# A change to a kernel

A Trainium2 kernel in raw Bass. Each change is traced through the code before it is run; then its result is given, and at the end why.

## The inputs

From the reference program:

~~~python
D_MODEL = 1024
BATCH = 1
SEQ = 256
DEPTH = 1
HEAD_DIM = 64
QBLOCK = 128
EPS = 1e-5
SWA_HEADS = 8
SWA_KV_HEADS = 2
SWA_WINDOW = 128
DIFF_HEADS = 4
NSA_HEADS = 8
NSA_KV_HEADS = 2
CMP_BLOCK = 32
CMP_STRIDE = 16
CMP_HIDDEN = 256
SEL_BLOCK = 64
SEL_TOPN = 16
SEL_QCHUNK = 32
NSA_WINDOW = 512
BRANCH_WIDTH = 512
N_BRANCHES = 3
N_EXPERTS = 32
TOP_K = 4
D_EXPERT = D_MODEL
SWIGLU_LIMIT = 7.0
SWIGLU_ALPHA = 1.702
MOE_BLOCK = 128
A_Q = SWA_HEADS * HEAD_DIM
A_KV = SWA_KV_HEADS * HEAD_DIM
B_QK = DIFF_HEADS * 2 * HEAD_DIM
B_V = DIFF_HEADS * 2 * HEAD_DIM
C_Q = NSA_HEADS * HEAD_DIM
C_KV = NSA_KV_HEADS * HEAD_DIM
NSA_GATES = NSA_HEADS * 3
MERGE_GATES = N_BRANCHES * D_MODEL
IN_SPLITS = (A_Q, A_KV, A_KV, B_QK, B_QK, B_V, C_Q, C_KV, C_KV, C_KV, C_KV, C_KV, C_KV, NSA_GATES, MERGE_GATES)
IN_WIDTH = sum(IN_SPLITS)
DEPTH_2 = 2
GRID_W = 64
CTX_LEN = 256
N_MOD = 9
D_FF = 2816
NA_HEADS = 8
NA_HEAD_DIM = 64
NA_WIDTH = NA_HEADS * NA_HEAD_DIM
NA_KH = 8
NA_KW = 16
def setup_inputs(seed=0):
    out = dict(first_inputs(seed))
    for name, value in second_inputs(seed + 1).items():
        if name != "x":
            out[name + "_2"] = value
    return out
def setup_inputs(seed=0):
    import zlib
    import numpy as np
    out = dict(_drawn_inputs(seed))
    spreads = {}
    factors = {'b_in': 3.574,
     'sinks': 7.095,
     'diff_lambda': 5.343,
     'cmp_pos': 5.94,
     'cmp_b1': 8.0,
     'cmp_b2': 8.0,
     'router_b': 3.652,
     'exp_b1': 8.0,
     'exp_b2': 8.0,
     'mod_b_2': 3.183,
     'norm_g_2': 3.962,
     'na_rpb_2': 8.0,
     'final_g_2': 2.865}
    for name, (base, spread) in spreads.items():
        noise = np.random.default_rng([zlib.crc32(name.encode()), seed]).standard_normal(out[name].shape)
        drawn = base * np.exp(spread * noise) if base else spread * noise
        out[name] = jnp.asarray(drawn.astype(out[name].dtype))
    for name, factor in factors.items():
        out[name] = (out[name] * factor).astype(out[name].dtype)
    return out
~~~

## The kernel

This version passes the check below. Parts that the changes do not touch are left out, as marked.

~~~python
from contextlib import ExitStack
import numpy as np
import concourse.bass as bass
from concourse import mybir
ALU = mybir.AluOpType
ACT = mybir.ActivationFunctionType
F32 = mybir.dt.float32
F32R = mybir.dt.float32r
BF16 = mybir.dt.bfloat16
I32 = mybir.dt.int32
AX_X = mybir.AxisListType.X
P = 128
D = 1024
T = 256
DC = D // P
TB = T // P
EPS1, EPS2 = 1e-5, 1e-6
# ... lines 18 to 25 left out
N_MOD = 9
# ... lines 27 to 36 left out
RING2, HIGHS = 8, 4
FFN_PASSES = ((0, 8), (8, 8), (16, 6))
FFNS = [(0, 0), (0, 1), (1, 0), (2, 0), (3, 0)]
CAP = 64
ROUNDS = -(-T // CAP)
PAIRS = N_EXPERTS // 2
# ... lines 43 to 66 left out
MODS = [(1, 0, g, 1) for g in range(6)] + [(2, layer, g, 2 if (layer, g) < (0, 5) else 1)
# ... lines 68 to 79 left out
PLACE_USES = [MOE_PLACES.count(q) for q in range(4)]
OVER_UNITS = ("gate0", "up0", "gate0_turn", "up0_turn", "down0", "result", "resultb")
OVER_PLACES = (0, 1, 2, 3, 0, 2, 1)
OVER_SLOTS, OVER_SIGNALS = 12, 9
OVER_AT = [0, 1, 2, 3, 4, 5, 6, 7, 16, 17, 18, 19]
MOE_USES = [PAIRS * PLACE_USES[q] + OVER_PLACES.count(q) for q in range(4)]
# ... lines 86 to 94 left out
class Plan:
# ... lines 96 to 101 left out
        self.place, self.landing, self.before = [], [], []
        self.since_mods = 0
        self.holder, self.times, self.places = {}, {}, RING1
        self.split_at, self.split_no = [], {}
# ... lines 106 to 115 left out
    def unit(self, name, n=1):
        self.units[name] = self.n_units
        self.n_units += n
# ... lines 119 to 124 left out
        before = self.n_mod_slots
# ... lines 126 to 148 left out
    def mod_slots(self, n):
        for _ in range(n):
            block_, layer, g, _ = MODS[self.n_mod_slots // 4]
# ... lines 152 to 156 left out
def make_plan():
# ... lines 158 to 209 left out
    p.moe_unit, p.moe_slot, p.moe_signals = p.n_units, len(p.stream), p.n_slot_signals
# ... lines 211 to 219 left out
    p.after_moe = p.n_units
    p.n_units = p.moe_unit + 4 * max(MOE_USES)
    p.unit("norm2")
    for e, (f, _) in enumerate(FFNS):
        if e >= 2:
            p.unit(f"norm{(7, 8, 10)[e - 2]}")
            p.since_mods = -2
        for ab in range(2):
            for n, (c0, nc_) in enumerate(FFN_PASSES):
                p.gemm(f"ffn{e}_{'ab'[ab]}{n}", "ffn_w13", f, DC, ab * FF + c0 * P, nc_ * P, 2,
                       mods_every=2, mods_end=len(MODS), split=True)
        if e < 2:
            p.unit(f"norm{4 + e}")
        p.gemm(f"ffn{e}_out", "ffn_w2", f, FC, 0, D, 2, mods_every=2, mods_end=len(MODS), split=True)
        assert e < 3 or p.n_mod_slots == 4 * len(MODS)
        if e == 1:
            p.gemm("even_qk", "even_w_in", 0, DC, 0, D, 2, split=True)
            p.gemm("even_vu", "even_w_in", 0, DC, D, D, 2, split=True)
            p.unit("norm6")
            p.gemm("even_ctx", "even_w_in", 0, DC, 512, D, 2, split=True)
# ... lines 240 to 249 left out
            p.gemm("even_out", "even_w_out", 0, DC, 0, D, 2)
        if e == 3:
            p.unit("norm9")
            for n in range(3):
                p.gemm(f"conv{n}", "conv_w_in", 0, DC, n * D, D, 2, split=True)
            p.gemm("conv_out", "conv_w_out", 0, DC, 0, D, 2)
# ... lines 256 to 269 left out
PLAN = make_plan()
U = PLAN.units
N_NORMS = 12
NORM_AFTER = {1: "w_out", 5: "ffn0_out", 7: "even_out", 8: "ffn2_out", 9: "ffn3_out", 10: "conv_out",
              11: "ffn4_out"}
ADDS = ["w_out", "ffn0_out", "ffn1_out", "even_out", "ffn2_out", "ffn3_out", "conv_out", "ffn4_out"]
NORM_SHIFT = {4: (0, 0, 1), 5: (0, 1, 0), 6: (0, 1, 1), 7: (0, 2, 0), 8: (1, 0, 0), 9: (1, 1, 0), 10: (1, 2, 0),
# ... lines 277 to 282 stand in the diff
    return sum(4 if in_parts(m) else m != 3 for m in range(n))
class Steps:
    def __init__(self, eng, sem):
        self.eng, self.sem, self.n, self.per_turn, self.turn, self.first = eng, sem, 0, 0, None, 0
# ... lines 287 to 291 left out
    def link(self, ins):
        self.done(ins)
        self.settle()
# ... lines 295 to 299 left out
def build(nc, ins, out):
    with ExitStack() as ctx:
# ... lines 302 to 304 left out
        def sem(name):
            if name not in sems:
                sems[name] = ctx.enter_context(nc.semaphore(name))
            return sems[name]
# ... lines 309 to 314 left out
        xT = sb("xT", [P, DC, T])
        hT_at = -(-nc.sbuf_base // 32) * 32
        hT = sb("hT", [P, DC, T])
        rstd = sb("rstd", [P, 2, T])
# ... lines 319 to 321 left out
        mod2 = sb("mod2", [P, 2, N_MOD, DC, 2])
        mod_sums = sb("mod_sums", [P, MOD_SUMS, D])
        stats = sb("stats", [P, 4, len(ATT), 4])
        small = sb("small", [P, 704])
# ... lines 326 to 330 left out
        def vec(name, *dims):
            at, width = VEC_AT[name]
            v = vecs[:, at:at + width]
            return v
# ... lines 335 to 337 left out
        ident, ones, before = const("ident"), const("ones"), const("before")
# ... lines 339 to 361 left out
        cT = area(0, DC, T)
# ... lines 363 to 390 left out
        h_nat_high, h_nat_low = rounded("h_nat_high", [P, TB, D]), rounded("h_nat_low", [P, TB, D])
        xg = rounded("xg", [P, DC, 2, 2 * CAP])
        hid = [rounded(f"hid{e}", [P, DC, 2, CAP]) for e in range(2)]
        sel = rounded("sel", [P, TB, 2, CAP])
# ... lines 395 to 399 left out
        w_high = sb_at("w_high", [P, HIGHS, SLOT], F32R, ring_at + 4 * RING2 * SLOT)
# ... lines 401 to 406 left out
        psum_full = sem("psum_full")
        psum_free = [sem(f"psum_free{i}") for i in range(4)]
        dve_steps = sem("dve_steps")
        def unit(u):
            return psum[:, u % 4, :]
        def open_unit(pe, u, turn=None, per_turn=0, free=None):
            n = u // 4
            if turn is not None:
                pe.wait_ge((free or psum_free)[u % 4], turn * (per_turn // 4) + n)
            elif n:
                pe.wait_ge((free or psum_free)[u % 4], n)
        def await_unit(eng, u, turn=None, per_turn=0, full=None):
            eng.wait_ge(full or psum_full, u + 1 if turn is None else turn * per_turn + (u + 1))
        def await_freed(eng, u, turn=None, per_turn=0, free=None):
            n = u // 4 + 1
            eng.wait_ge((free or psum_free)[u % 4], n if turn is None else turn * (per_turn // 4) + n)
        def await_slot(pe, s):
            pe.wait_ge(landed[PLAN.place[s]], 16 * PLAN.landing[s])
        def await_release(eng, s):
            kind, n = PLAN.released[s]
            eng.wait_ge({"slots": slots_used, "units": psum_full, "mods": sem("mod_slots_used")}[kind], n)
        def slot_ap(s, rows=2, cols=D):
            return ring[:, PLAN.place[s], 0:rows * cols].rearrange("p (k n) -> p k n", k=rows)
        def high_ap(m, cols):
# ... lines 431 to 439 stand in the diff
            return v.rearrange("p b (k n) -> p b k n", k=per_bank)
# ... lines 441 to 448 left out
        class Turn:
            def __init__(self, turn, experts, columns, full_base, free_base, signals, gathers, x):
# ... lines 451 to 453 left out
                self.full, self.used, self.free = (psum_full, slots_used, psum_free) if not x else \
# ... lines 455 to 462 left out
            def unit(self, name):
                return psum[:, self.place(name), :]
            def await_unit(self, eng, name):
                eng.wait_ge(self.full, self.full_base + (self.number(name) + 1))
            def await_freed(self, eng, name):
                eng.wait_ge(self.free[self.place(name)], self.free_base[self.place(name)] + (self.use(name) + 1))
            def open_unit(self, eng, name):
                eng.wait_ge(self.free[self.place(name)], self.free_base[self.place(name)] + self.use(name))
            def free_unit(self, ins_, name):
                ins_.then_inc(self.free[self.place(name)], 1)
# ... lines 473 to 487 left out
        def first_turn(i, experts=None):
            return Turn(i, experts or (i * 2, i * 2 + 1), i * 2, i * TURN_UNITS + PLAN.moe_unit,
                        [i * PLACE_USES[q] + PLAN.moe_unit // 4 for q in range(4)], PLAN.moe_signals, i, "")
# ... lines 491 to 516 left out
        def many(eng):
            eng.wait_ge(sem("count_ready"), 1)
            return eng.value_load(route_ints[0:1, 0:1], min_val=0, max_val=T)
# ... lines 520 to 523 left out
        def _(sp):
# ... lines 525 to 530 left out
            sp.dma_start(xT[:, :, :], ins["xT"].rearrange("(k p) t -> p k t", p=P)).then_inc(sem("x_landed"), 16)
# ... lines 532 to 539 left out
            with sp.If(many(sp) > CAP):
                sp.wait_ge(psum_full, PLAN.after_moe)
# ... lines 542 to 544 left out
            for part in range(H_PARTS):
                two = slice(2 * part, 2 * part + 2)
                sp.wait_ge(sem("y_parts"), part + 1)
                sp.dma_start(out.rearrange("(k p) t -> p k t", p=P)[:, two, :], hT[:, two, :]).then_inc(
# ... lines 549 to 551 left out
        def _(pool):
# ... lines 553 to 556 left out
            pool.wait_ge(sem("x_ready"), 7)
# ... lines 558 to 560 left out
        def _(act):
# ... lines 562 to 564 left out
            act.activation(cs[:, :], vec("c"), ACT.Silu).then_inc(sem("cond_ready"), 1)
            act.activation(cs2[:, :, :], vec("cond2").rearrange("p (k s) -> p k s", s=2), ACT.Silu).then_inc(
                sem("cond_ready"), 1)
            def norm(n, src, squares):
                if n in NORM_AFTER:
                    name = NORM_AFTER[n]
                    for part in range(4):
                        two = slice(2 * part, 2 * part + 2)
                        if part % 2 == 0:
                            act.wait_ge(sem("x_chunks"), 2 * ADDS.index(name) + part // 2 + 1)
                        else:
                            await_freed(act, U[name] + part // 2)
                        act.activation(squares[:, two, :], src[:, two, :], ACT.Square).then_inc(
                            sem("squares_ready"), 1)
                else:
                    act.activation(squares, src, ACT.Square).then_inc(sem("squares_ready"), 1)
                await_freed(act, U[f"norm{n}"])
                act.activation(rstd[:, 1, :], rstd[:, 0, :], ACT.Sqrt).then_inc(sem("root_ready"), 1)
# ... lines 583 to 589 left out
            for b in range(TB):
# ... lines 591 to 593 left out
                act.activation(small[:, 24 * b:24 * b + 24], unit(u)[:, 7 * P:7 * P + 24],
                               ACT.Sigmoid).then_inc(psum_free[u % 4], 1)
            def piece(name, z, dst):
# ... lines 597 to 601 left out
                last.then_inc(psum_free[u % 4], 1)
# ... lines 603 to 614 left out
            last.then_inc(psum_free[U["cmp_hidden"] % 4], 1)
# ... lines 616 to 625 left out
            def exps(s):
# ... lines 627 to 634 left out
                last.then_inc(psum_free[u % 4], 1)
                if kind == "swa":
                    act.activation(stats[:, 3, s, :], stats[:, 3, s, :], ACT.Exp).then_inc(sem("sink_exp"), 1)
            def turned(s):
# ... lines 639 to 642 left out
                act.activation(probsT[:, 0:n], unit(u)[:, 0:n], ACT.Copy).then_inc(psum_free[u % 4], 1)
# ... lines 644 to 656 left out
            act.activation(small[:, 400:408], small[:, 400:408], ACT.Sqrt).then_inc(sem("subln_root"), 1)
            for b in range(3):
                u = U["branch_turn"] + b
                await_unit(act, u)
                act.activation(oT[:, 4 * b:4 * b + 4, :], unit(u).rearrange("p (c t) -> p c t", c=4),
                               ACT.Copy).then_inc(psum_free[u % 4], 1)
            norm(1, xT[:, :, :], hT[:, :, :])
            act.wait_ge(sem("x_ready"), 1)
            act.dma_start(cT, ins["ctxT"].rearrange("(k p) t -> p k t", p=P)).then_inc(sem("ctx_landed"), 16)
# ... lines 666 to 683 left out
            act.activation(gateT[0:N_EXPERTS, :], unit(u)[0:N_EXPERTS, 0:T], ACT.Copy).then_inc(psum_free[u % 4], 1)
# ... lines 685 to 692 left out
            def high(c, *slots):
                for j in slots:
                    c.await_used(act, j - HIGHS)
                    c.await_slot(act, j)
                    act.activation(high_ap(j, D), slot_ap(PLAN.moe_slot + j), ACT.Copy).then_inc(
                        sem("expert_high_ready" + c.x), 1)
            def experts(c, last=False, over=False):
# ... lines 700 to 741 left out
                    gathered(half, c.unit(f"gather{half}"), c.x)
                if not last:
# ... lines 744 to 753 stand in the diff
                        act.wait_ge(full_x, r * ROUND_UNITS + (TURN_UNITS + half + 1))
                        gathered(half, psum[:, 2 + half, :], "_x")
# ... lines 756 to 758 left out
            for part in range(4):
                two = slice(2 * part, 2 * part + 2)
# ... lines 761 to 769 stand in the diff
                    m = highs[0]
                    s = PLAN.split_at[m]
                    cols = PLAN.stream[s][5]
                    if m < HIGHS:
                        await_release(act, moe_end - HIGHS + m)
                    else:
                        await_release(act, PLAN.split_at[m - HIGHS])
# ... lines 777 to 782 stand in the diff
                    if k % 2 == 0:
                        act.wait_ge(sem("h_whole"), H_PARTS * (n - 3) + k // 2 + 1)
                    last = act.activation(h_high[:, k, :], hT[:, k, :], ACT.Identity,
                                          bias=mod2[:, layer, 3 * which, k, t:t + 1])
                    if k % 2 == 1:
                        last.then_inc(sem("h_high_ready"), 1)
# ... lines 789 to 795 stand in the diff
                        await_unit(act, u)
# ... lines 797 to 802 stand in the diff
                    for half in range(2):
                        k = min(4, nc_ - 4 * half)
                        c = c0 + 4 * half
                        await_freed(act, U[name] + half)
                        act.activation(m_high[:, c:c + k, :], hm[:, c:c + k, :], ACT.Copy).then_inc(
                            sem("m_high_ready"), 1)
# ... lines 809 to 815 stand in the diff
                half, blk = r % 2, r // 2
                act.dma_start(rpb[64 * half:64 * half + 64, 8 * blk:8 * blk + 8, :],
                              ins["rpb"][:, :, (7 - r) * GRID_W:(7 - r + ROWS) * GRID_W]).then_inc(
                    sem("rpb_landed"), 16)
            def norm_ctx():
                act.wait_ge(sem("ctx_landed"), 16)
                norm(4, cT, hT[:, :, :])
                split_h(4)
            def norm_tokens():
                norm(5, xT[:, :, :], hT[:, :, :])
                split_h(5)
# ... lines 827 to 838 stand in the diff
            act.dma_start(pool_band, ins["pool_band"]).then_inc(sem("band_landed"), 16)
            norm(6, cT, hT[:, :, :])
            split_h(6)
            projected("even_ctx", (z2k[:, :, T:2 * T], 1.0), (z2v[:, :, T:2 * T], 1.0))
            for n in range(2):
                u = U["na_vturn"] + n
                await_unit(act, u)
                act.activation(vnat2[:, 2 * n:2 * n + 2, :], unit(u).rearrange("p (b c) -> p b c", b=2),
                               ACT.Copy).then_inc(psum_free[u % 4], 1)
            u = U["pool_map"]
            await_unit(act, u)
            act.activation(pool_mapped, unit(u).rearrange("p (b c) -> p b c", b=2), ACT.Copy).then_inc(
                psum_free[u % 4], 1)
            def na_exps(s):
# ... lines 853 to 859 left out
                last.then_inc(psum_free[u % 4], 1)
            def na_turned(s):
                u = U[f"na_turn{s}"]
                await_unit(act, u)
                act.activation(na_probsT, unit(u), ACT.Copy).then_inc(psum_free[u % 4], 1)
# ... lines 865 to 871 left out
            act.activation(cat[:, 0:4, :], unit(u).rearrange("p (c t) -> p c t", c=4), ACT.Copy).then_inc(
                psum_free[u % 4], 1)
            for n, e in ((7, 2), (8, 3)):
                norm(n, xT[:, :, :], hT[:, :, :])
                split_h(n)
                ffn(e)
            norm(9, xT[:, :, :], hT[:, :, :])
# ... lines 879 to 881 left out
            high_parts(ahead_of("conv2"))
            norm(10, xT[:, :, :], hT[:, :, :])
            split_h(10)
            ffn(4)
            norm(11, xT[:, :, :], hT[:, :, :])
        @block.tensor
        def _(pe):
            def gemm(name, k_chunks, n_chunks, operands, parts_ready=None, halves_last=False):
# ... lines 890 to 894 left out
                def products(k, js):
                    w = slot_ap(slots[k // 2], 2, n_chunks * P)
                    for j in js:
                        mm = pe.matmul(unit(u0 + j // 4)[:, (j % 4) * T:(j % 4 + 1) * T],
                                       w[:, k % 2, (c0 + j) * P:(c0 + j + 1) * P], rhs(k),
                                       start=(k == 0 and j % 2 == 0), stop=(k == k_chunks - 1),
                                       skip_group_check=True)
                        if k == k_chunks - 1 and (j % 4 == 3 or j == n - 1):
                            mm.then_inc(psum_full, 1)
                    if k % 2 == 1 and k != k_chunks - 1 and js[-1] == n - 1:
                        mm.then_inc(slots_used, 1)
                def await_parts(k):
                    if k % 2 == 0:
                        if parts_ready:
                            parts_ready(k)
                        await_slot(pe, slots[k // 2])
                together = k_chunks - 4 if halves_last else k_chunks
                for k in range(together):
                    await_parts(k)
                    products(k, range(n))
                for half in range(2):
                    for k in range(together, k_chunks):
                        if half == 0:
                            await_parts(k)
                        products(k, range(4 * half, 4 * half + 4))
            def split_gemm(name, k_chunks, n_chunks, high, low, parts_ready=None, halves_last=False):
                slots, u0 = PLAN.slots[name], U[name]
                def products(k, half):
                    s = slots[k // 2]
                    wh, wl = high_ap(PLAN.split_no[s], n_chunks * P), low_ap(s, n_chunks * P)
                    for j in range(4 * half, min(4 * half + 4, n_chunks)):
                        dst = unit(u0 + half)[:, (j % 4) * T:(j % 4 + 1) * T]
                        cols = slice(j * P, (j + 1) * P)
                        first, last = k == 0 and j % 2 == 0, k == k_chunks - 1
                        pe.matmul(dst, wh[:, k % 2, cols], high[:, k, :], start=first, stop=False,
                                  skip_group_check=True)
                        pe.matmul(dst, wh[:, k % 2, cols], low[:, k, :], start=False, stop=False,
                                  skip_group_check=True)
                        mm = pe.matmul(dst, wl[:, k % 2, cols], high[:, k, :], start=False, stop=last,
                                       skip_group_check=True)
                    if last:
                        mm.then_inc(psum_full, 1)
                    if half == 1 and k % 2 == 1 and not last:
                        mm.then_inc(slots_used, 1)
                def await_parts(k):
                    if k % 2 == 0:
# ... lines 941 to 950 stand in the diff
                for half in range(2):
                    for k in range(together, k_chunks):
                        if half == 0:
                            await_parts(k)
                        products(k, half)
            def after_norm(n):
                return lambda k: pe.wait_ge(sem("h_parts"), H_PARTS * (n - 3) + k // 2 + 1)
            def mod_sum(n):
# ... lines 959 to 967 left out
                mm.then_inc(psum_full, 1)
# ... lines 969 to 978 stand in the diff
                    if n == 2:
                        mm = pe.matmul(unit(u)[:, 512:512 + T], mod_sums[:, 0, k * P:(k + 1) * P], squares[:, k, :],
                                       start=(k == 0), stop=(k == DC - 1))
                mm.then_inc(psum_full, 1)
            def h_rhs(k):
                return hT[:, k, :]
            pe.wait_ge(sem("consts_landed"), 16)
            norm(0, hT)
# ... lines 987 to 997 left out
            for b in range(TB):
# ... lines 999 to 1002 left out
                mm.then_inc(psum_full, 1)
            def piece(name):
# ... lines 1005 to 1008 left out
                for k in range(DC):
                    for j in range(2):
                        mm = pe.matmul(unit(u)[:, j * T:(j + 1) * T], w[:, k, j * P:(j + 1) * P], hT[:, k, :],
                                       start=(k == 0 and j == 0), stop=(k == DC - 1), skip_group_check=True)
                mm.then_inc(psum_full, 1)
# ... lines 1014 to 1026 left out
            mm.then_inc(psum_full, 1)
            hidden = small[:, 64:192].rearrange("p (m f c) -> p m f c", m=2, f=2)
            w2 = vec("cmp_w2").rearrange("p (m f c) -> p m f c", m=2, f=2)
# ... lines 1030 to 1041 left out
            mm.then_inc(psum_full, 1)
# ... lines 1043 to 1054 left out
            mm.then_inc(psum_full, 1)
            piece("zpiece3")
            pe.wait_ge(sem("cmp_probs"), 1)
            for b in range(TB):
# ... lines 1059 to 1062 left out
                mm.then_inc(psum_full, 1)
            def scores(s):
# ... lines 1065 to 1073 left out
                mm.then_inc(psum_full, 1)
            def turn(s):
# ... lines 1076 to 1084 left out
                mm.then_inc(psum_full, 1)
            def apply(s):
# ... lines 1087 to 1097 left out
                mm.then_inc(psum_full, 1)
# ... lines 1099 to 1108 left out
            mm.then_inc(psum_full, 1)
# ... lines 1110 to 1122 left out
            for br in range(3):
# ... lines 1124 to 1129 left out
                mm.then_inc(psum_full, 1)
# ... lines 1131 to 1141 left out
            for k in range(DC):
                if k % 2 == 0:
                    pe.wait_ge(sem("h1_parts"), k // 2 + 1)
                for b in range(TB):
                    mm = pe.transpose(unit(U["h_turn"] + b)[:, k * P:(k + 1) * P], hT[:, k, b * P:(b + 1) * P], ident)
                    if k == DC - 1:
                        mm.then_inc(psum_full, 1)
# ... lines 1149 to 1154 left out
            mm.then_inc(psum_full, 1)
# ... lines 1156 to 1164 left out
            pe.matmul(unit(u)[:, 2 * E:3 * E], ones, mask[:, E:2 * E], start=False, stop=True).then_inc(psum_full, 1)
# ... lines 1166 to 1170 left out
            mm.then_inc(psum_full, 1)
            await_freed(pe, u)
            pe.wait_ge(sem("b2_landed"), 16)
            for k in range(DC):
# ... lines 1175 to 1179 left out
                if k % 4 == 3:
                    mm.then_inc(psum_full, 1)
            for name in PLAN.pads:
                open_unit(pe, U[name])
                pe.matmul(unit(U[name])[:, 0:E], before, mask[:, 0:E], start=True, stop=True).then_inc(psum_full, 1)
# ... lines 1185 to 1196 left out
            for half in range(2):
                open_unit(pe, U["gather"] + half)
                gather(unit(U["gather"] + half), half).then_inc(psum_full, 1)
            pe.wait_ge(sem("xg_ready"), 2)
            for half in range(2):
                pe.sem_inc(psum_free[2 + half], 1)
            def experts(c, last=False, over=False):
# ... lines 1204 to 1220 left out
                def turn_rows(name, of, rows, e=None):
# ... lines 1222 to 1224 left out
                    for k in range(DC):
                        mm = pe.matmul(u[:, k * CAP:(k + 1) * CAP], moe_buf(rows)[:, k * P:(k + 1) * P], const("fold"),
# ... lines 1227 to 1254 left out
                def gathers_taken():
                    pe.wait_ge(sem("xg_ready" + c.x), c.gathers * 2 + 4)
                    for half in range(2):
                        pe.sem_inc(c.free[MOE_PLACES[MU[f"gather{half}"]]], 1)
# ... lines 1259 to 1274 left out
                gather_next()
                down(1, range(DC), 20)
# ... lines 1277 to 1288 stand in the diff
                    pe.wait_ge(sem("sel_ready_x"), r * (PAIRS + 1) + 1)
                    for half in range(2):
# ... lines 1291 to 1293 left out
                    for half in range(2):
                        pe.sem_inc(free_x[2 + half], 1)
# ... lines 1296 to 1306 stand in the diff
                        split_gemm(f"ffn{e}_{'ab'[ab]}{n}", DC, nc_, h_high, h_low,
                                   after_norm(normed) if (ab, n) == (0, 0) else None)
                        mod_sums_of(f"ffn{e}_{'ab'[ab]}{n}")
                if norm_between is not None:
                    norm(norm_between, hT)
                split_gemm(f"ffn{e}_out", FC, DC, m_high, m_low,
                           lambda k: pe.wait_ge(sem("ffn_hidden"), 6 * e + k // 4 + 1), halves_last=True)
                mod_sums_of(f"ffn{e}_out")
            ffn(0, 3, 4)
            ffn(1, 4, 5)
            split_gemm("even_qk", DC, DC, h_high, h_low, after_norm(5))
            split_gemm("even_vu", DC, DC, h_high, h_low)
            norm(6, hT)
# ... lines 1320 to 1322 left out
            for n in range(2):
# ... lines 1324 to 1330 left out
                mm.then_inc(psum_full, 1)
            await_freed(pe, U["even_vu"] + 1)
            pw = vec("pool_w").rearrange("p (g n) -> p g n", g=4)
# ... lines 1334 to 1339 left out
            mm.then_inc(psum_full, 1)
# ... lines 1341 to 1348 left out
            mm.then_inc(psum_full, 1)
            def na_scores(s):
# ... lines 1351 to 1357 left out
                mm.then_inc(psum_full, 1)
# ... lines 1359 to 1362 left out
            for s in range(len(NA_STEPS)):
# ... lines 1364 to 1373 left out
                mm.then_inc(psum_full, 1)
# ... lines 1375 to 1382 left out
                mm.then_inc(psum_full, 1)
# ... lines 1384 to 1390 left out
            mm.then_inc(psum_full, 1)
# ... lines 1392 to 1406 left out
        def _(dve):
# ... lines 1408 to 1413 left out
            def free(ins_, u):
                ins_.then_inc(psum_free[u % 4], 1)
            def finish(ins_, u, done):
                free(ins_, u)
                await_freed(dve, u)
                dve.sem_inc(sem(done), 1)
            dve.wait_ge(sem("vecs_landed"), 16)
            dve.wait_ge(sem("cond_ready"), 2)
            def mod_slot(i):
                n, pair = divmod(i, 4)
                block_, layer, g, conds = MODS[n]
# ... lines 1425 to 1445 left out
                if pair == 3:
                    dve.sem_inc(sem("mod_partials"), 1)
            def modulation(n):
                block_, layer, g, conds = MODS[n]
# ... lines 1450 to 1471 left out
            def root(n, eps):
# ... lines 1473 to 1475 left out
                dve.wait_ge(sem("root_ready"), n + 1)
                link(dve.reciprocal(rstd[:, 0, :], rstd[:, 1, :]))
            def norm(n, src, dst, scale, shift, eps):
                root(n, eps)
                parts(n, src, dst, scale, shift)
# ... lines 1481 to 1547 left out
            dve.tensor_tensor(small[:, 192:196], unit(u)[:, 30:128:32], vec("cmp_b1"), ALU.add).then_inc(
# ... lines 1549 to 1651 left out
            dve.tensor_scalar(small[:, 400:408], small[:, 400:408], 1.0 / P, EPS1, ALU.mult, ALU.add).then_inc(
# ... lines 1653 to 1737 left out
            dve.sem_inc(sem("gates_ready"), 1)
# ... lines 1739 to 1785 left out
            def low(c, *slots):
                for j in slots:
                    dve.wait_ge(sem("expert_high_ready" + c.x), c.turn * TURN_SLOTS + (j + 1))
                    dve.tensor_tensor(low_ap(PLAN.moe_slot + j, D), slot_ap(PLAN.moe_slot + j),
                                      high_ap(j, D).bitcast(F32), ALU.subtract).then_inc(
# ... lines 1791 to 1796 left out
            def experts(c, steps, last=False, over=False):
# ... lines 1798 to 1826 left out
                def add_over():
                    acc_to_x(steps.link)
                    for k in range(DC):
# ... lines 1830 to 1832 left out
                        last = dve.scalar_tensor_tensor(xT[:, k, :], c.unit(name)[:, (k % 4) * T:(k % 4 + 1) * T],
                                                        mod1[:, 5, k:k + 1], xT[:, k, :], ALU.mult, ALU.add)
# ... lines 1835 to 1853 left out
                low(c, 22, 23)
                if not last:
# ... lines 1856 to 1861 stand in the diff
                steps.leave(PAIRS)
            for k in range(DC):
                gain = vec("final1")[:, k:k + 1]
                last = dve.tensor_scalar(mod_sums[:, 0, k * P:(k + 1) * P], ones, gain, gain, ALU.mult, ALU.mult)
# ... lines 1866 to 1872 stand in the diff
                for name in ("result", "resultb"):
                    over_turn().await_freed(dve, name)
                dve.memset(acc, 0.0).then_inc(sem("acc_cleared"), 1)
                dve.wait_ge(sem("acc_cleared"), 1)
                dve.scalar_tensor_tensor(place2[:, :, 0:E], busiest[:, None, :].broadcast_to([P, TB, E]), -float(CAP),
                                         place2[:, :, 0:E], ALU.mult, ALU.add).then_inc(sem("busiest_shifted"), 1)
                dve.wait_ge(sem("busiest_shifted"), 1)
                def before_pairs(r):
                    dve.tensor_scalar(place2[:, :, 0:E], place2[:, :, 0:E], -float(CAP), None, ALU.add).then_inc(
# ... lines 1882 to 1885 left out
                def later(c, last=False):
# ... lines 1887 to 1889 left out
                rounds_loop(dve, before_pairs, later)
                acc_to_x(lambda last: last.then_inc(sem("x_final"), 1))
                dve.wait_ge(sem("x_final"), 1)
# ... lines 1893 to 1911 stand in the diff
                    if s in PLAN.split_no:
                        m, cols = PLAN.split_no[s], PLAN.stream[s][5]
                        dve.wait_ge(sem("w_high_ready"), m + 1)
                        dve.tensor_tensor(low_ap(s, cols), slot_ap(s, 2, cols), high_ap(m, cols).bitcast(F32),
                                          ALU.subtract).then_inc(sem("w_split"), 1)
                    elif mods_done[0] < len(PLAN.mod_at) and PLAN.mod_at[mods_done[0]] == s:
# ... lines 1918 to 1923 stand in the diff
            def ffn(e, layer, which, between=None):
                t = FFNS[e][1]
                for n in range(len(FFN_PASSES)):
# ... lines 1927 to 1933 stand in the diff
                        dst = hm[:, c0 + 4 * half:c0 + 4 * half + k, :]
# ... lines 1935 to 1940 stand in the diff
                        dve.wait_ge(sem("m_high_ready"), 6 * e + 2 * n + half + 1)
                        dve.tensor_tensor(m_low[:, c:c + k, :], hm[:, c:c + k, :],
                                          m_high[:, c:c + k, :].bitcast(F32), ALU.subtract).then_inc(
                            sem("ffn_hidden"), 1)
                    modulations_of(f"ffn{e}_b{n}")
                if between:
                    between()
                low_parts(ahead_of(f"ffn{e}_out"))
                finish(*add_to((xT, cT)[t], U[f"ffn{e}_out"], mod2[:, layer, 3 * which + 2, :, t]), "x_ready")
                modulations_of(f"ffn{e}_out")
            parts(3, xT, hT, gain3, mod2[:, 0, 0, :, 0])
            dve.wait_ge(sem("root_ready"), 4)
            link(dve.reciprocal(small[:, 0:T], small[:, T:2 * T]))
            for k in range(DC):
                last = dve.scalar_tensor_tensor(xT[:, k, :], xT[:, k, :], vec("final1")[:, k:k + 1], small[:, 0:T],
                                                ALU.mult, ALU.mult)
            link(last)
            ffn(0, 0, 0, lambda: norm2(4, 0, 0, 1))
            ffn(1, 0, 0, lambda: norm2(5, 0, 1))
            low_parts(ahead_of("even_qk"))
            low_parts(ahead_of("even_vu"))
            norm2(6, 0, 1, 1)
            low_parts(ahead_of("even_ctx"))
            u = U["pool_out"]
            await_unit(dve, u)
            for g in range(4):
                last = dve.tensor_scalar(cat[:, 4 + g, :], unit(u)[:, g * T:(g + 1) * T],
                                         vec("pool_scale")[:, g:g + 1], None, ALU.mult)
            free(last, u)
# ... lines 1970 to 1981 left out
            for s in range(len(NA_STEPS)):
# ... lines 1983 to 1987 left out
                link(dve.reciprocal(stats[:, 2, s, 0:2], stats[:, 2, s, 0:2]))
                await_unit(dve, u)
                free(dve.tensor_tensor(na_o[:, blk, P * pair:P * pair + P].rearrange("p (h d) -> p h d", h=2),
# ... lines 1991 to 2058 left out
def kernel(**inputs):
# ... lines 2060 to 2082 left out
    vec = {
# ... lines 2084 to 2122 left out
~~~

## The check

Each version is built for the chip and then run in the instruction-level simulator with its race detector on. The run must end, and the outputs must be finite and agree with the reference within bounds. A version can fail by a data race, a semaphore race, a deadlock, NaN or inf, wrong values, a read of memory that it has not written, or a refusal by the build. The simulator fills memory that was never written with NaN and refuses most reads of bytes that still belong to an earlier tile. The race detector takes semaphore waits and drains, with what follows from them, as order. Queue order serves between TensorE's matmuls and transposes, except in the row-tile case below; on another engine it does not order a compute instruction's write after an earlier compute instruction's read, whatever the distance. It also counts as data races, when nothing orders them, two engines on one PSUM bank and 32-partition quadrant, reads included; two matmuls from different row tiles of one tiling mode into one bank and quadrant; and two Pool instructions in which different Q7 cores both read or both write the same 16 partitions, the cores being counted from each operand's start partition. A wait on an engine's compute instruction covers its earlier compute instructions. Most reads of SBUF or PSUM bytes last written under another tensor's name are refused, padding included.

## Change 1, to the kernel above

~~~diff
--- before.py
+++ after.py
@@ -277,6 +277,7 @@
               3: (0, 0, 0)}
 H_PARTS = 4
 BOUNDARY = 2
+BEFORE_NORM = set(NORM_AFTER.values()) | {"ffn1_out"}
 def in_parts(n):
     return n in NORM_AFTER or n == 2
 def squares_before(n):
@@ -431,9 +432,9 @@
             return w_high[:, m % HIGHS, 0:2 * cols].rearrange("p (k n) -> p k n", k=2)
         def low_ap(s, cols):
             return w_low[:, PLAN.place[s], 0:2 * cols].rearrange("p (k n) -> p k n", k=2)
-        def ahead_of(name):
+        def ahead_of(name, most=HIGHS):
             last = PLAN.slots[name][-1]
-            later = [s for s in PLAN.split_at if s > last][:BOUNDARY if name in NORM_AFTER.values() else HIGHS]
+            later = [s for s in PLAN.split_at if s > last][:BOUNDARY if name in BEFORE_NORM else most]
             return (later[-1] if later else last) + 1
         def four_chunks(bank_pair, per_bank, cols):
             v = bank_pair.rearrange("p (b n) -> p b n", b=2)[:, :, 0:per_bank * cols]
@@ -744,10 +745,11 @@
                     high(c, *NEXT_SLOTS)
                 rows("down1", "y_rows1", 1.0 / ALPHA)
             high(first_turn(0), 0, 1, 2)
+            most = many(act)
             with act.Fori(0, PAIRS) as i:
                 experts(first_turn(i))
             experts(over_turn(), over=True)
-            with act.If(many(act) > CAP):
+            with act.If(most > CAP):
                 act.wait_ge(psum_full, PLAN.after_moe)
                 def before_pairs(r):
                     for half in range(2):
@@ -761,9 +763,6 @@
                 if part % 2 == 0:
                     over_turn().await_freed(act, "result" + "b" * (part // 2))
                 act.activation(hT[:, two, :], xT[:, two, :], ACT.Square).then_inc(sem("squares_ready"), 1)
-            act.wait_ge(sem("both_sums"), 1)
-            act.activation(rstd[:, 1, :], rstd[:, 0, :], ACT.Sqrt).then_inc(sem("root_ready"), 1)
-            act.activation(small[:, T:2 * T], small[:, 0:T], ACT.Sqrt).then_inc(sem("root_ready"), 1)
             highs = [0]
             def high_parts(until):
                 while highs[0] < len(PLAN.split_at) and PLAN.split_at[highs[0]] < until:
@@ -777,6 +776,10 @@
                     await_slot(act, s)
                     act.activation(high_ap(m, cols), slot_ap(s, 2, cols), ACT.Copy).then_inc(sem("w_high_ready"), 1)
                     highs[0] += 1
+            high_parts(PLAN.split_at[BOUNDARY])
+            act.wait_ge(sem("both_sums"), 1)
+            act.activation(rstd[:, 1, :], rstd[:, 0, :], ACT.Sqrt).then_inc(sem("root_ready"), 1)
+            act.activation(small[:, T:2 * T], small[:, 0:T], ACT.Sqrt).then_inc(sem("root_ready"), 1)
             def split_h(n):
                 layer, which, t = NORM_SHIFT[n]
                 for k in range(DC):
@@ -789,7 +792,7 @@
             def ffn(e, before_out=None):
                 for n, (c0, nc_) in enumerate(FFN_PASSES):
                     name = f"ffn{e}_a{n}"
-                    high_parts(ahead_of(name))
+                    high_parts(ahead_of(name, HIGHS - 1))
                     for half in range(2):
                         u = U[name] + half
                         k = min(4, nc_ - 4 * half)
@@ -797,6 +800,7 @@
                         act.activation(hm[:, c0 + 4 * half:c0 + 4 * half + k, :],
                                        unit(u)[:, 0:k * T].rearrange("p (c t) -> p c t", c=k),
                                        ACT.Silu).then_inc(psum_free[u % 4], 1)
+                    high_parts(ahead_of(name))
                 for n, (c0, nc_) in enumerate(FFN_PASSES):
                     name = f"ffn{e}_b{n}"
                     high_parts(ahead_of(name))
@@ -809,7 +813,6 @@
                 if before_out:
                     before_out()
                 high_parts(ahead_of(f"ffn{e}_out"))
-            high_parts(PLAN.split_at[BOUNDARY])
             split_h(3)
             act.wait_ge(sem("x_ready"), 2)
             for r in range(ROWS):
@@ -827,12 +830,13 @@
             ffn(0, norm_ctx)
             ffn(1, norm_tokens)
             def projected(name, *parts):
-                high_parts(ahead_of(name))
+                high_parts(ahead_of(name, HIGHS - 1))
                 for half, (dst, scale) in enumerate(parts):
                     u = U[name] + half
                     await_unit(act, u)
                     act.activation(dst, unit(u).rearrange("p (c t) -> p c t", c=4), ACT.Copy, scale=scale).then_inc(
                         psum_free[u % 4], 1)
+                high_parts(ahead_of(name))
             projected("even_qk", (z2q, HD ** -0.5), (z2k[:, :, 0:T], 1.0))
             projected("even_vu", (z2v[:, :, 0:T], 1.0), (z2u, 1.0))
             act.wait_ge(sem("x_ready"), 4)
@@ -941,10 +945,13 @@
                         pe.wait_ge(sem("w_split"), PLAN.split_no[slots[k // 2]] + 1)
                         if parts_ready:
                             parts_ready(k)
+                await_parts(0)
                 for half in range(2):
                     open_unit(pe, u0 + half)
+                    for k in range(2):
+                        products(k, half)
                 together = k_chunks - 4 if halves_last else k_chunks
-                for k in range(together):
+                for k in range(2, together):
                     await_parts(k)
                     for half in range(2):
                         products(k, half)
@@ -969,10 +976,12 @@
             def mod_sums_of(name):
                 for n in PLAN.mods_after[name]:
                     mod_sum(n)
-            def norm(n, squares):
+            def norm(n, squares, before_last=None):
                 u = U[f"norm{n}"]
                 open_unit(pe, u)
                 for k in range(DC):
+                    if k == DC - 1 and before_last:
+                        before_last()
                     if k % 2 == 0 and (k == 0 or in_parts(n)):
                         pe.wait_ge(sem("squares_ready"), squares_before(n) + k // 2 + 1)
                     mm = pe.matmul(unit(u)[:, 0:T], ones, squares[:, k, :], start=(k == 0), stop=(k == DC - 1))
@@ -1277,12 +1286,13 @@
                 gathers_taken()
                 result(0, False)
                 result(1, True)
+            most = many(pe)
             with pe.Fori(0, PAIRS) as i:
                 experts(first_turn(i))
             experts(over_turn(), over=True)
-            for q in range(4):
-                pe.wait_ge(psum_free[q], PLAN.moe_unit // 4 + MOE_USES[q])
-            with pe.If(many(pe) > CAP):
+            with pe.If(most > CAP):
+                for q in range(4):
+                    pe.wait_ge(psum_free[q], PLAN.moe_unit // 4 + MOE_USES[q])
                 pe.sem_inc(full_x, TURN_UNITS)
                 pe.sem_inc(used_x, TURN_SIGNALS)
                 def before_pairs(r):
@@ -1296,11 +1306,13 @@
                 rounds_loop(pe, before_pairs, experts)
                 for q in range(4):
                     pe.wait_ge(free_x[q], 1 + ROUND_USES[q] * (ROUNDS - 1))
-            pe.sem_inc(psum_full, U["norm2"] - PLAN.after_moe)
             for q in range(4):
                 if MOE_USES[q] < max(MOE_USES):
                     pe.sem_inc(psum_free[q], max(MOE_USES) - MOE_USES[q])
-            norm(2, hT)
+            def results_added():
+                pe.wait_ge(sem("x_ready"), 2)
+                pe.sem_inc(psum_full, U["norm2"] - PLAN.after_moe)
+            norm(2, hT, results_added)
             def ffn(e, normed, norm_between=None):
                 for ab in range(2):
                     for n, (c0, nc_) in enumerate(FFN_PASSES):
@@ -1856,6 +1868,7 @@
                     low(c, *NEXT_SLOTS)
                 add_result()
             low(first_turn(0), 0, 1, 2)
+            most = many(dve)
             with dve.Fori(0, PAIRS) as i:
                 steps.enter(i, 6)
                 experts(first_turn(i), steps)
@@ -1866,7 +1879,7 @@
             link(last)
             link(dve.tensor_scalar(mod_sums[:, 0, :], mod_sums[:, 0, :], 1.0 / D, None, ALU.mult))
             experts(over_turn(busiest_expert(dve)), steps, over=True)
-            with dve.If(many(dve) > CAP):
+            with dve.If(most > CAP):
                 for q in range(4):
                     dve.sem_inc(free_x[q], 1)
                 steps_x = Steps(dve, sem("dve_steps_x"))
@@ -1893,19 +1906,6 @@
             for name in ("result", "resultb"):
                 over_turn().await_freed(dve, name)
             dve.sem_inc(sem("x_ready"), 1)
-            gain3 = small[:, 696:696 + DC]
-            link(dve.tensor_tensor(gain3, vec("final1"), mod2[:, 0, 1, :, 0], ALU.mult))
-            u = U["norm2"]
-            await_unit(dve, u)
-            link(dve.tensor_scalar(small[:, 0:T], unit(u)[:, 0:T], 1.0 / D, EPS1, ALU.mult, ALU.add))
-            free(dve.scalar_tensor_tensor(rstd[:, 0, :], small[:, 0:T], EPS2, unit(u)[:, 512:512 + T], ALU.mult, ALU.add), u)
-            await_freed(dve, u)
-            dve.sem_inc(sem("both_sums"), 1)
-            dve.wait_ge(sem("root_ready"), 3)
-            link(dve.reciprocal(rstd[:, 0, :], rstd[:, 1, :]))
-            def norm2(n, layer, which, t=0):
-                norm(n, (xT[:, :, :], cT)[t], hT[:, :, :], mod2[:, layer, 3 * which + 1, :, t],
-                     mod2[:, layer, 3 * which, :, t], EPS2)
             lows, mods_done, at = [0], [4 * L1_MODS], [moe_end]
             def low_parts(until):
                 for s in range(at[0], until):
@@ -1918,6 +1918,20 @@
                         mod_slot(mods_done[0])
                         mods_done[0] += 1
                 at[0] = max(at[0], until)
+            gain3 = small[:, 696:696 + DC]
+            link(dve.tensor_tensor(gain3, vec("final1"), mod2[:, 0, 1, :, 0], ALU.mult))
+            low_parts(PLAN.split_at[BOUNDARY - 1] + 1)
+            u = U["norm2"]
+            await_unit(dve, u)
+            link(dve.tensor_scalar(small[:, 0:T], unit(u)[:, 0:T], 1.0 / D, EPS1, ALU.mult, ALU.add))
+            free(dve.scalar_tensor_tensor(rstd[:, 0, :], small[:, 0:T], EPS2, unit(u)[:, 512:512 + T], ALU.mult, ALU.add), u)
+            await_freed(dve, u)
+            dve.sem_inc(sem("both_sums"), 1)
+            dve.wait_ge(sem("root_ready"), 3)
+            link(dve.reciprocal(rstd[:, 0, :], rstd[:, 1, :]))
+            def norm2(n, layer, which, t=0):
+                norm(n, (xT[:, :, :], cT)[t], hT[:, :, :], mod2[:, layer, 3 * which + 1, :, t],
+                     mod2[:, layer, 3 * which, :, t], EPS2)
             def modulations_of(name):
                 for n in PLAN.mods_after[name]:
                     modulation(n)
@@ -1927,7 +1941,7 @@
                     low_parts(ahead_of(f"ffn{e}_a{n}"))
                     modulations_of(f"ffn{e}_a{n}")
                 for n, (c0, nc_) in enumerate(FFN_PASSES):
-                    low_parts(ahead_of(f"ffn{e}_b{n}"))
+                    low_parts(ahead_of(f"ffn{e}_b{n}", HIGHS - 1))
                     for half in range(2):
                         k = min(4, nc_ - 4 * half)
                         u = U[f"ffn{e}_b{n}"] + half
@@ -1935,6 +1949,7 @@
                         await_freed(dve, U[f"ffn{e}_a{n}"] + half)
                         await_unit(dve, u)
                         free(dve.tensor_tensor(dst, chunks(u, k), dst, ALU.mult), u)
+                    low_parts(ahead_of(f"ffn{e}_b{n}"))
                     for half in range(2):
                         k = min(4, nc_ - 4 * half)
                         c = c0 + 4 * half
~~~

### Trace

1. Hunks in diff order.
 - `BEFORE_NORM` adds `ffn1_out`, and `ahead_of` gains `most`.
 - ACT: `many(act)` moves before the pair loop. The two Sqrts move after `high_parts(PLAN.split_at[BOUNDARY])`. `ffn` and `projected` split their `high_parts` around the evacuations.
 - PE: `split_gemm` opens unit 0, runs k=0,1 on it, then does the same for unit 1. `norm` gains `before_last`. `many(pe)` moves up, the four `psum_free` waits move inside the If, and the `psum_full` padding moves into norm 2.
 - DVE: `many(dve)` moves up. The norm-2 block moves after the definition of `low_parts` and gains a call to it. The b passes split their `low_parts`.

2. `ahead_of`. With last slot L of a gemm, `most=3` reaches the third split slot after L, and the later call reaches the fourth. High copy m waits for release of `split_at[m - HIGHS]`. The third slot ahead therefore needs the slot before L, and the fourth needs L. Neither needs the evacuation that now sits between the calls. PE can finish L from highs already made, so this closes with `await_release(act, PLAN.split_at[m - HIGHS])`.

3. Can ACT and DVE cross in the a passes? DVE calls `low_parts(ahead_of(a_n))`, whose last wait is the fourth high. ACT makes it after evacuating a_n, which needs only PE. PE needs `w_split` for a_n's own slots, done in earlier calls or first in this one, so there is no cycle. In the b passes ACT makes the fourth high before `m_high`. It needs b_n's gemm complete, and units b_n reuse the places of b_(n-2), which DVE freed earlier in its own order. DVE takes three lows, multiplies, takes the fourth, then waits `m_high_ready`, which ACT issues after its fourth high. This closes too.

4. `ffn1_out` now looks ahead 2. The four `even_qk` slots need more: `projected` first calls `high_parts(ahead_of(name, HIGHS - 1))`, before `await_unit`, and DVE calls `low_parts(ahead_of("even_qk"))`. All four are made. For `even_vu` and `even_ctx`, the fourth high comes after evacuation, and DVE's wait on it holds back nothing ACT needs for that evacuation.

5. `split_gemm`. For 8 chunks without `halves_last`: `await_parts(0)`, open u0, k=0,1 half 0; open u0+1, k=0,1 half 1; then k=2..7. Start is set at k=0 for even j, one per 512-column bank, so each bank gets one clearing matmul before its partner's first write. `slots_used` fires once at half 1, k=1. With `halves_last` and 22 chunks, `together`=18; with 8 it is 4. Every k is covered once. For six chunks, half 1 has j=4,5. The wait `ffn_hidden >= 6 * e + 1` covers k=0,1, because a step covers four k. The sums keep their k order.

6. `many` before the loops waits `count_ready >= 1` and reads `route_ints`. The incrementing line is left out. The same engines waited on it later, and it comes from routing counts, which no printed line of the pair loop writes. The name `most` holds a register value through the loop; no printed line rewrites it.

7. `psum_full` padding. Could it run ahead of a result matmul's increment? `results_added` waits `x_ready >= 2`. The count is 1 from `w_out` and 2 from DVE's `dve.sem_inc(sem("x_ready"), 1)`, after both results were freed. Those matmuls have completed and `psum_full` really stands at `after_moe`. Waiters at or below that value are truly met. Norm 2's own increment is on k=7, issued after the padding. The hook runs at k=7 and the last squares wait is at k=6. DVE gives `x_ready` before it waits for norm 2, so there is no cycle.

8. `psum_free` padding no longer follows the four waits when the If is not taken. Can a pad meet `over_turn().await_freed(..., "result")` early? `OVER_PLACES` puts result in 2 and resultb in 1. A pad on place 1 or 2 would let ACT and DVE pass before the add. It exists only if `MOE_USES` there is below the maximum; over counts are 2, 2, 2, 1, so place 3 is the lightest if the pair counts are equal. `MOE_PLACES` is left out, so the pads on 1 and 2 cannot be settled. `gathers_taken()` directly before `result(0, ...)` is consistent with results reusing a gather place, which would make place 2 busy rather than light. This stays open.

9. For padded place 0 or 3: `up0_turn` and `down0` are read before the result matmuls can have their inputs. Norm 2's `open_unit` on place 0 needs the complete total, real frees included, so an early pad cannot open it.

10. ACT's early high copies. `high_parts(PLAN.split_at[BOUNDARY])` makes m=0,1, guarded by `await_release(act, moe_end - HIGHS + m)` and `await_slot`. On the overflow path, ACT's squares need the final xT, after the last round's results; ACT's wait there is left out. The copies need no norm-2 result.

11. DVE's early lows. `low_parts(PLAN.split_at[BOUNDARY - 1] + 1)` covers m=0,1, matching ACT. It could write `mod_sums[:, 0]`, which PE reads in norm 2, only if a mod slot lies between those two splits and maps to row 0. The bound stops just after split 1; `since_mods` at that point is unseen. `w_low` places are guarded through the landed slot and its release. `small[:, 696:704]` is disjoint from 0:512.

12. Sqrts: ACT issues highs, then waits `both_sums`; DVE waits for those highs, then raises `both_sums`. The order is consistent on both engines, and `root_ready` counts 3 and 4 stay the same.

13. Weighing. No printed line shows a certain fault. The riskiest change is the unguarded `psum_free` padding, a possible semaphore race on place 1 or 2 that depends on unseen places. Second is a mod slot overwriting row 0. The `psum_full` move is closed by `pe.wait_ge(sem("x_ready"), 2)`. The forecast is that the version will pass, with a semaphore race as the main alternative.

Verdict before the run: it passes the check (chance of passing: 63 in 100).

### Result

The version passed the check. It also gave the right result on a Trainium2 chip.

## Why change 1 passed

A near version failed with a semaphore race:

~~~text
SemaphoreRace: PE (I-6289) increments semaphore 113:psum_full from 343 to 376 and is not ordered after DVE (I-17606)'s wait for it >= 342, which can be met by PE (I-5320) (incremented it to 342) and also by this update: on hardware the wait may pass after either.
~~~

From that version to this one:

~~~diff
--- before.py
+++ after.py
@@ -977,8 +977,10 @@
                 for n in PLAN.mods_after[name]:
                     mod_sum(n)
-            def norm(n, squares):
+            def norm(n, squares, before_last=None):
                 u = U[f"norm{n}"]
                 open_unit(pe, u)
                 for k in range(DC):
+                    if k == DC - 1 and before_last:
+                        before_last()
                     if k % 2 == 0 and (k == 0 or in_parts(n)):
                         pe.wait_ge(sem("squares_ready"), squares_before(n) + k // 2 + 1)
@@ -1305,9 +1307,11 @@
                 for q in range(4):
                     pe.wait_ge(free_x[q], 1 + ROUND_USES[q] * (ROUNDS - 1))
-            pe.sem_inc(psum_full, U["norm2"] - PLAN.after_moe)
             for q in range(4):
                 if MOE_USES[q] < max(MOE_USES):
                     pe.sem_inc(psum_free[q], max(MOE_USES) - MOE_USES[q])
-            norm(2, hT)
+            def results_added():
+                pe.wait_ge(sem("x_ready"), 2)
+                pe.sem_inc(psum_full, U["norm2"] - PLAN.after_moe)
+            norm(2, hT, results_added)
             def ffn(e, normed, norm_between=None):
                 for ab in range(2):
~~~

The easiest break is PE's bulk increment of `psum_full`. Before the change, four unconditional `psum_free` waits stood between the over turn and `pe.sem_inc(psum_full, U["norm2"] - PLAN.after_moe)`. They made PE wait until every result unit had been read. The change puts them inside `pe.If(most > CAP)`, so nothing holds PE there when the branch is not taken.

The near version has the bulk increment at that point. Its message shows a step from 343 to 376, an increment of 33, that DVE's wait for `>= 342` could also be met by. The PE matmul increment to 342 was meant to meet it. That wait is likely DVE's wait for the over turn's `result` unit, 343 being `resultb`.

The passing version puts `pe.wait_ge(sem("x_ready"), 2)` directly before the increment. DVE raises `x_ready` only after `over_turn().await_freed` for `result` and `resultb`, so its waits on those units have passed. The hook runs at `k == DC - 1`, after seven chunks of norm 2 and before norm 2's own `psum_full` increment. DVE does not need norm 2 to raise `x_ready`, so no cycle forms. The rule comes from the message: an increment that could also meet a wait must be ordered after that wait, or after the increments that the wait counted.

The trace in hindsight. The forecast was right. Step 7 decided it, naming `x_ready >= 2` as the order for the moved increment. Step 13 ranked the `psum_free` padding as riskiest; the near run shows the `psum_full` increment was the one that needed the new wait.

Step 3 is false in "units b_n reuse the places of b_(n-2)": with two units per gemm and four places, that can hold only for n=2. By that spacing, where no mod unit comes between, b_0 and b_1 follow a_1 and a_2, which ACT frees.

Step 8's case of equal pair counts does not arise: padding of 33, with one from place 3's over count, leaves 32 over 16 pairs. Its doubt, and step 11's about row 0, are settled in the simulator by the pass. Steps 6, 8, 10 and 11 rested partly on left-out lines.

To carry over. When waits move into a conditional branch, check every bulk semaphore increment that followed them: on the untaken path, something must still order it, for every consumer's wait it could satisfy, after that wait or after the increments that the wait counted.
